# A change to a kernel

A Trainium2 kernel in raw Bass. Each change is traced through the code before it is run; then its result is given, and at the end why.

## The inputs

From the reference program:

~~~python
D_MODEL = 1024
BATCH = 1
SEQ = 256
DEPTH = 2
N_A_LAYERS = max(1, DEPTH // 2)
N_B_LAYERS = DEPTH - N_A_LAYERS
D_RNN = D_MODEL
N_RG_BLOCKS = 8
RG_BW = D_RNN // N_RG_BLOCKS
CONV_WIDTH = 4
RG_C = 8.0
N_HEADS = 8
HEAD_DIM = 128
D_ATTN = N_HEADS * HEAD_DIM
MOBA_BLOCK = 256
MOBA_TOPK = 3
Q_CHUNK = 64
ROPE_THETA = 10000.0
EPS = 1e-6
NEG_INF = -1e30
kernel_name = "hawk_moba_yoco_hybrid"
_drawn_inputs = setup_inputs
def setup_inputs(seed: int = 0) -> dict:
    key = jax.random.key(seed)
    ks = jax.random.split(key, 24)
    f32 = jnp.float32
    nA, nB = N_A_LAYERS, N_B_LAYERS
    def nrm(k, shape, scale):
        return jax.random.normal(k, shape, f32) * scale
    x = jax.random.normal(ks[0], (BATCH, SEQ, D_MODEL), f32)
    a_norm = 1.0 + nrm(ks[1], (nA, D_MODEL), 0.02)
    a_in_w = nrm(ks[2], (nA, D_MODEL, 2 * D_RNN), D_MODEL ** -0.5)
    a_conv_w = nrm(ks[3], (nA, CONV_WIDTH, D_RNN), CONV_WIDTH ** -0.5)
    a_conv_b = nrm(ks[4], (nA, D_RNN), 0.02)
    a_r_w = nrm(ks[5], (nA, N_RG_BLOCKS, RG_BW, RG_BW), RG_BW ** -0.5)
    a_r_b = nrm(ks[6], (nA, D_RNN), 0.02)
    a_i_w = nrm(ks[7], (nA, N_RG_BLOCKS, RG_BW, RG_BW), RG_BW ** -0.5)
    a_i_b = nrm(ks[8], (nA, D_RNN), 0.02)
    a_c = jax.random.uniform(ks[9], (nA, D_RNN), f32, 0.9, 0.999)
    a_base = a_c ** (1.0 / RG_C)
    a_lambda = jnp.log(a_base) - jnp.log1p(-a_base)
    a_out_w = nrm(ks[10], (nA, D_RNN, D_MODEL), D_RNN ** -0.5)
    kv_norm = 1.0 + nrm(ks[11], (D_MODEL,), 0.02)
    kv_w = nrm(ks[12], (D_MODEL, 2 * D_ATTN), D_MODEL ** -0.5)
    k_norm = 1.0 + nrm(ks[13], (HEAD_DIM,), 0.02)
    b_norm = 1.0 + nrm(ks[14], (nB, D_MODEL), 0.02)
    b_in_w = nrm(ks[15], (nB, D_MODEL, 2 * D_ATTN), D_MODEL ** -0.5)
    q_norm = 1.0 + nrm(ks[16], (nB, HEAD_DIM), 0.02)
    b_out_w = nrm(ks[17], (nB, D_ATTN, D_MODEL), D_ATTN ** -0.5)
    return {"x": x, "a_norm": a_norm, "a_in_w": a_in_w, "a_conv_w": a_conv_w, "a_conv_b": a_conv_b,
            "a_r_w": a_r_w, "a_r_b": a_r_b, "a_i_w": a_i_w, "a_i_b": a_i_b, "a_lambda": a_lambda,
            "a_out_w": a_out_w, "kv_norm": kv_norm, "kv_w": kv_w, "k_norm": k_norm,
            "b_norm": b_norm, "b_in_w": b_in_w, "q_norm": q_norm, "b_out_w": b_out_w}
def setup_inputs(seed=0):
    import zlib
    import numpy as np
    out = dict(_drawn_inputs(seed))
    spreads = {}
    factors = {'a_norm': 6.02,
     'a_r_b': 8.0,
     'a_i_b': 8.0,
     'kv_norm': 8.0,
     'k_norm': 8.0,
     'b_norm': 8.0,
     'q_norm': 8.0}
    for name, (base, spread) in spreads.items():
        noise = np.random.default_rng([zlib.crc32(name.encode()), seed]).standard_normal(out[name].shape)
        drawn = base * np.exp(spread * noise) if base else spread * noise
        out[name] = __import__('jax').numpy.asarray(drawn.astype(out[name].dtype))
    for name, factor in factors.items():
        out[name] = (out[name] * factor).astype(out[name].dtype)
    return out
~~~

## The kernel

This version passes the check below. Parts that the changes do not touch are left out, as marked.

~~~python
from contextlib import ExitStack
import concourse.bass as bass
from concourse import mybir
P = 128
F32 = mybir.dt.float32
F32R = mybir.dt.float32r
BF16 = mybir.dt.bfloat16
ALU = mybir.AluOpType
ACT = mybir.ActivationFunctionType
AX_X = mybir.AxisListType.X
EPS = 1e-6
NEG_INF = -1e30
RG_C = 8.0
VECTORS = ["conv_w0", "conv_w1", "conv_w2", "conv_w3", "conv_b", "r_b", "i_b", "lambda", "a_norm", "kv_norm", "b_norm"]
def hybrid_trunk(nc, xT, x, in_w, r_w, i_w, a_out_w, kv_w, b_in_w, b_out_w, vectors, head_norms, rope_cs, identity, y):
    D, S = xT.shape
    KT = D // P
    TT = S // P
    NB = r_w.shape[0]
    CH = 512
    UK = 2
    UPC = KT // UK
    DH = P
    H = D // DH
    HG = CH // DH
# ... lines 26 to 34 left out
    CHUNKS += [(cols(b_out_w, c), None) for c in range(2)]
    KINDS = ["k", "q", "v", "k", "q", "v", "g", "g"]
# ... lines 37 to 66 stand in the diff
        def sem(name):
            return ctx.enter_context(nc.semaphore(name))
        raw = sb("raw", [P, RAW, UK, CH])
        w_hi = sb("w_hi", [P, WR, KT, CH], F32R)
        w_lo = sb("w_lo", [P, WR, KT, CH], F32R)
        act_hi = sb("act_hi", [P, KT, S], F32R)
        act_lo = sb("act_lo", [P, KT, S], F32R)
        mix_hi = sb("mix_hi", [P, KT, S], F32R)
        mix_lo = sb("mix_lo", [P, KT, S], F32R)
        buf = [sb(f"buf{n}", [P, KT * S]) for n in range(5)]
        scratch = sb("scratch", [P, 2560])
        rope_t = sb("rope_t", [P, 4, TT, DH])
# ... lines 79 to 81 left out
        ones = sb("ones", [P, P])
        head_norm = sb("head_norm", [P, 2, DH])
        rope_b = sb("rope_b", [P, TT * CH])
        vec = sb("vec", [P, len(VECTORS), KT])
        lru = sb("lru", [P, 8, KT])
        small = sb("small", [P, 160])
# ... lines 88 to 91 left out
        xT_sb, decay = ch3(buf[0]), ch3(buf[0])
        conv, mix = ch3(buf[1]), ch3(buf[1])
        rgate, state = ch3(buf[2]), ch3(buf[2])
        normed, igate = ch3(buf[3]), ch3(buf[3])
        square, drive = ch3(buf[4]), ch3(buf[4])
        ms0, y0, t0, rstd0 = (buf[2][:, n * S:(n + 1) * S] for n in range(4))
# ... lines 98 to 102 left out
        att = [tok3(buf[1])[:, 1], tok3(buf[1])[:, 0]]
        att = [r.rearrange("p (t c) -> p t c", t=TT) for r in att]
# ... lines 105 to 108 left out
        sq_sb = scratch[:, 0:CH]
        swap_sb = scratch[:, CH:2 * CH]
        tg = scratch[:, 0:2 * CH].rearrange("p (r c) -> p r c", r=2)
        prob = scratch[:, 1024:1024 + 768].rearrange("p (r c) -> p r c", r=2)
        probT = scratch[:, 1792:1792 + 768].rearrange("p (r c) -> p r c", r=2)
        def V(name):
            return vec[:, VECTORS.index(name), :]
        decay_half, decay_neg, rb_half, ib_half = lru[:, 0, :], lru[:, 1, :], lru[:, 2, :], lru[:, 3, :]
        ssq = small[:, 0:4].rearrange("p (t d) -> p t d", t=TT)
        ms1, rstd1, rhalf1, nt1 = (small[:, 4 + 2 * n:6 + 2 * n] for n in range(4))
        ssk = small[:, 12:20]
        msk, nyk, ntk = small[:, 20:28], small[:, 28:36], small[:, 36:44]
# ... lines 121 to 126 left out
        bank = [ctx.enter_context(nc.psum_tensor(f"bank{n}", [P, 512], F32)) for n in range(8)]
        xT_in = [sem(f"xT_in{n}") for n in range(UPC)]
        x_in, vec_in, gate_w_in, table_in, ident_in = (sem(n) for n in ("x_in", "vec_in", "gate_w_in", "table_in", "ident_in"))
# ... lines 130 to 135 left out
        squared, stat_done, ms0_done, y0_done, rstd0_done = (sem(n) for n in ("squared", "stat_done", "ms0_done", "y0_done", "rstd0_done"))
        h_done_s, hhi_done, hlo_done = sem("normed_done"), sem("normed_hi"), sem("normed_lo")
        x_done, ri_done, g_done = sem("x_done"), sem("ri_done"), sem("g_done")
        tap0_done, conv_done = sem("tap0_done"), sem("conv_done")
        gates_done, decay_done = sem("gates_done"), sem("decay_done")
        ix_done, a2_done, w_done, m_done = (sem(n) for n in ("ix_done", "a2_done", "w_done", "m_done"))
        b_done, scan_done, tg_done, gs_done, mix_done = (sem(n) for n in ("b_done", "scan_done", "tg_done", "gs_done", "mix_done"))
        mhi_done, mlo_done = sem("mix_hi_done"), sem("mix_lo_done")
        o_done, x1_done, x1sq_done = sem("out_a_done"), sem("x1_done"), sem("x1sq_done")
# ... lines 145 to 151 stand in the diff
        pv_done, on_done = sem("pv_done"), sem("on_done")
        tgb_done, og_done, ot_done = sem("tgb_done"), sem("og_done"), sem("ot_done")
        f_done, y_done = sem("f_done"), sem("y_done")
        gate_read, add_done = sem("gate_read"), sem("add_done")
        dve_step = sem("dve_step")
        def acc_free(n):
# ... lines 158 to 160 left out
            kind = KINDS[m // 2]
# ... lines 162 to 182 left out
        def _(sp):
            def load(u):
                if u >= RAW:
                    sp.wait_ge(lo_done, u - RAW + 1)
# ... lines 187 to 196 stand in the diff
            sp.dma_start(iw, i_w.rearrange("n i j -> i n j")).then_inc(gate_w_in, 16)
            load(RAW - 1)
            sp.dma_start(ident[:, :], identity).then_inc(ident_in, 16)
            for n in range(4):
                sp.dma_start(rope_t[:, n], rope_cs[n % 2]).then_inc(table_in, 16)
            for n in range(2):
                sp.dma_start(head_norm[:, n], head_norms[n, :].partition_broadcast(P)).then_inc(table_in, 16)
# ... lines 204 to 213 left out
        def heads(ap):
            return ap.rearrange("p (h d) -> p h d", d=DH)
# ... lines 216 to 224 left out
        def _(pool):
# ... lines 226 to 242 left out
        def _(act):
            def split_hi(u):
# ... lines 245 to 251 left out
                else:
                    for k in range(UK):
                        last = nc.scalar.activation(w_hi[:, c % WR, k0 + k, :], raw[:, u % RAW, k], ACT.Copy,
                                                    scale=V(gamma)[:, k0 + k:k0 + k + 1])
                    last.then_inc(hi_done, 1)
            def inv_sqrt(ready, count, ms, out, done):
                act.wait_ge(ready, count)
                nc.scalar.activation(out, ms, ACT.Ln).then_inc(done, 1)
                act.wait_ge(done, 2 * count - 1)
                nc.scalar.activation(out, out, ACT.Exp, scale=-0.5).then_inc(done, 1)
            nc.scalar.preload_act_table_set("natural_log_exp_and_others")
            act.wait_ge(lam_abs, 1)
            nc.scalar.activation(lru[:, 5, :], lru[:, 4, :], ACT.Exp, scale=-1.0).then_inc(lam_exp, 1)
            for n in range(UPC):
                act.wait_ge(xT_in[n], 16)
                nc.scalar.activation(square[:, n * UK:(n + 1) * UK, :], xT_sb[:, n * UK:(n + 1) * UK, :],
                                     ACT.Square).then_inc(squared, 1)
            split_hi(0)
            inv_sqrt(ms0_done, 1, ms0, y0, y0_done)
            split_hi(1)
            nc.scalar.preload_act_table_set("exp_and_others")
# ... lines 273 to 280 stand in the diff
                if b == 0:
                    act.wait_ge(lru_made, 1)
                nc.scalar.activation(rgate[:, b, :], pri[:, 0:S], ACT.Tanh, scale=0.5, bias=rb_half[:, b:b + 1]).then_inc(gates_done, 1)
                nc.scalar.activation(igate[:, b, :], pri[:, S:2 * S], ACT.Tanh, scale=0.5, bias=ib_half[:, b:b + 1]).then_inc(gates_done, 1)
                act.wait_ge(gates_done, 2 * b + 1)
                nc.scalar.activation(decay[:, b, :], rgate[:, b, :], ACT.Exp, scale=decay_half[:, b:b + 1],
# ... lines 287 to 292 stand in the diff
            def x1T_hi(i):
                t, d = i % TT, i // TT
                act.wait_ge(xt_done, i + 1)
                nc.scalar.activation(act_hi[:, 4 * d:4 * d + 4, t * P:(t + 1) * P], heads(turn_bank("x1T", i)[:, :]),
                                     ACT.Copy).then_inc(xhi_done, 1)
            for b in range(NB):
                act.wait_ge(x_done, b + 1)
                nc.scalar.activation(conv[:, b, :], bank[b % 4][:, 0:S], ACT.Identity, scale=V("conv_w3")[:, b:b + 1],
                                     bias=V("conv_b")[:, b:b + 1]).then_inc(tap0_done, 1)
# ... lines 302 to 307 stand in the diff
                nc.scalar.activation(drive[:, 2 * p:2 * p + 2, :], drive[:, 2 * p:2 * p + 2, :], ACT.Sqrt, scale=0.25).then_inc(m_done, 1)
            nc.scalar.preload_act_table_set("exp_and_others")
            for b in range(NB):
# ... lines 311 to 317 stand in the diff
            mix_part_hi(NB // 2 - 1)
            nc.scalar.preload_act_table_set("natural_log_exp_and_others")
            for i in range(4):
                t, d = i % TT, i // TT
                act.wait_ge(x1_done, i + 1)
# ... lines 323 to 334 stand in the diff
                    i = 2 * kq + t
                    act.wait_ge(t_done, i + 1)
                    nc.scalar.activation(dst[:, HG * (kq // 2):HG * (kq // 2 + 1), t * P:(t + 1) * P],
                                         heads(turn_bank("kqT", i)[:, :]), ACT.Copy).then_inc(tcopy_done, 1)
            def exps(h):
                act.wait_ge(nb_done, h + 1)
                if h >= 2:
                    act.wait_ge(pt_done, h - 1)
                sc = bank[6 + h % 2]
                nc.scalar.activation(prob[:, h % 2, 0:P], sc[:, 0:P], ACT.Exp, scale=q_scale[:, 0, h:h + 1],
                                     bias=nbias[:, 0, h:h + 1], accum_out=psum_l[:, h, 0:1])
                nc.scalar.activation(prob[:, h % 2, P:3 * P], sc[:, P:3 * P], ACT.Exp, scale=q_scale[:, 1, h:h + 1],
                                     bias=nbias[:, 1, h:h + 1], accum_out=psum_l[:, h, 1:2]).then_inc(p_done, 1)
            def oT_hi(i):
                t, g = i % TT, i // TT
                act.wait_ge(ot_done, i + 1)
# ... lines 351 to 357 stand in the diff
                    m = seen["k"]
# ... lines 359 to 367 stand in the diff
                else:
                    m = seen["g"]
                    seen["g"] += 1
                    if m == 0:
                        act.wait_ge(kq_done, 4)
# ... lines 373 to 392 stand in the diff
            def step(ins):
                steps[0] += 1
                ins.then_inc(dve_step, 1)
                dve.wait_ge(dve_step, steps[0])
            def split_lo(u):
                c, k0 = u // UPC, (u % UPC) * UK
                dve.wait_ge(hi_done, u + 1)
                gamma = CHUNKS[c][1]
                if gamma is None:
                    nc.vector.tensor_tensor(w_lo[:, c % WR, k0:k0 + UK, :], raw[:, u % RAW], w_hi[:, c % WR, k0:k0 + UK, :].bitcast(F32),
                                            ALU.subtract).then_inc(lo_done, 1)
                else:
                    for k in range(UK):
                        last = nc.vector.scalar_tensor_tensor(w_lo[:, c % WR, k0 + k, :], raw[:, u % RAW, k], V(gamma)[:, k0 + k:k0 + k + 1],
                                                              w_hi[:, c % WR, k0 + k, :].bitcast(F32), ALU.mult, ALU.subtract)
# ... lines 408 to 416 stand in the diff
            nc.vector.tensor_tensor(mag, V("lambda"), neg, ALU.max).then_inc(lam_abs, 1)
            step(nc.vector.tensor_scalar(rb_half, V("r_b"), 0.5, None, ALU.mult))
            step(nc.vector.tensor_scalar(ib_half, V("i_b"), 0.5, None, ALU.mult))
            dve.wait_ge(lam_exp, 1)
            step(nc.vector.tensor_scalar(q, e, 2.0, None, ALU.add))
            step(nc.vector.reciprocal(s_, q))
# ... lines 423 to 428 left out
            step(nc.vector.tensor_scalar(neg, neg, 0.0, -RG_C / 2, ALU.max, ALU.mult))
            step(nc.vector.scalar_tensor_tensor(decay_half, q, -RG_C, neg, ALU.mult, ALU.add))
            nc.vector.tensor_scalar(decay_neg, decay_half, -1.0, None, ALU.mult).then_inc(lru_made, 1)
            dve.wait_ge(stat_done, 1)
            nc.vector.tensor_scalar(ms0, bank[6][:, 0:S], 1.0 / D, EPS, ALU.mult, ALU.add).then_inc(ms0_done, 1)
            split_lo(0)
# ... lines 435 to 449 stand in the diff
                for back in (1, 2, 3):
                    if back > 1:
                        dve.wait_ge(conv_done, 3 * b + back - 1)
                    nc.vector.scalar_tensor_tensor(conv[:, b, back:S], px[:, 0:S - back], V(f"conv_w{3 - back}")[:, b:b + 1],
                                                   conv[:, b, back:S], ALU.mult, ALU.add).then_inc(conv_done, 1)
# ... lines 455 to 462 stand in the diff
                dve.wait_ge(m_done, b // 2 + 1)
                dve.wait_ge(ix_done, b + 1)
# ... lines 465 to 467 left out
                nc.vector.tensor_tensor_scan(state[:, b, :], decay[:, b, :], igate[:, b, :], 0.0, ALU.mult, ALU.add).then_inc(scan_done, 1)
# ... lines 469 to 478 left out
            for b in range(NB):
                convolve(b)
                split_lo(UPC + b)
# ... lines 482 to 491 stand in the diff
            mix_part_lo(NB // 2 - 1)
            def x1T_lo(i):
                t, d = i % TT, i // TT
                dve.wait_ge(xhi_done, i + 1)
                nc.vector.tensor_tensor(act_lo[:, 4 * d:4 * d + 4, t * P:(t + 1) * P], heads(turn_bank("x1T", i)[:, :]),
                                        act_hi[:, 4 * d:4 * d + 4, t * P:(t + 1) * P].bitcast(F32), ALU.subtract).then_inc(xlo_done, 1)
            dve.wait_ge(scan_done, NB)
            for i in range(4):
                t, d = i % TT, i // TT
                dve.wait_ge(o_done, i + 1)
                if i == 0:
# ... lines 503 to 511 stand in the diff
            nc.vector.tensor_scalar(ms1, ms1, 1.0 / D, EPS, ALU.mult, ALU.add).then_inc(ms1_done, 1)
            dve.wait_ge(ms1_done, 1)
# ... lines 514 to 532 stand in the diff
                        last = nc.vector.tensor_tensor(heads(slot[:, t]), heads(slot[:, t]),
                                                       n3[:, t].unsqueeze(2).to_broadcast([P, HG, DH]), ALU.mult)
                    last.then_inc(kq_done, 1)
                else:
                    g = kq // 2
# ... lines 538 to 543 stand in the diff
                nc.vector.reduce_max(smax[:, 0, h:h + 1], sc[:, 0:P], AX_X)
                step(nc.vector.reduce_max(smax[:, 1, h:h + 1], sc[:, P:3 * P], AX_X))
                nc.vector.tensor_tensor(nbias[:, :, h], smax[:, :, h], q_nscale[:, :, h], ALU.mult).then_inc(nb_done, 1)
            def probT_copy(h):
                dve.wait_ge(pt_done, h + 1)
                if h >= 2:
                    dve.wait_ge(pv_done, h - 1)
                nc.vector.tensor_copy(probT[:, h % 2], turn_bank("pT", h)[:, 0:3 * P]).then_inc(ptc_done, 1)
            def attend(u):
                g, h0 = 2 * u // HG, 2 * u % HG
                dve.wait_ge(pv_done, 2 * u + 2)
                step(nc.vector.reciprocal(recip_l[:, 2 * u:2 * u + 2, :], psum_l[:, 2 * u:2 * u + 2, :]))
                for hh in range(2):
                    last = nc.vector.tensor_tensor(att[g][:, :, (h0 + hh) * DH:(h0 + hh + 1) * DH],
                                                   bank[3][:, hh * 2 * P:(hh + 1) * 2 * P].rearrange("p (t d) -> p t d", t=TT),
                                                   recip_l[:, 2 * u + hh, :].unsqueeze(2).to_broadcast([P, TT, DH]), ALU.mult)
                last.then_inc(on_done, 1)
            def oT_lo(i):
                t, g = i % TT, i // TT
                dve.wait_ge(mhi_done, NB // 2 + i + 1)
# ... lines 564 to 622 stand in the diff
                nc.vector.tensor_tensor(y_sb[:, i], bank[(16 + i) % 3][:, :], x1[:, t, d * CH:(d + 1) * CH], ALU.add).then_inc(y_done, 1)
            oT_lo(3)
            for i in range(4):
                residual(i)
        @block.tensor
        def _(pe):
            def product(out, a_hi, a_lo, w, start, stop):
# ... lines 630 to 632 left out
            def weights_ready(c, k):
# ... lines 634 to 644 stand in the diff
                for k in range(KT):
# ... lines 646 to 652 left out
                    last = nc.tensor.matmul(out, wl, act_hi[:, k, :], start=False, stop=(k == KT - 1))
# ... lines 654 to 677 left out
            def x1_turn(i):
                t, d = i % TT, i // TT
                out = turn_bank("x1T", i)
                pe.wait_ge(x1_done, i + 1)
                pe.wait_ge(*turn_free("x1T", i))
                if i == 0:
                    pe.wait_ge(ident_in, 16)
                for k in range(4):
                    last = nc.tensor.transpose(out[:, k * P:(k + 1) * P], x1[:, t, d * CH + k * P:d * CH + (k + 1) * P], ident[:, :])
                last.then_inc(xt_done, 1)
            for i in range(4):
                t, d = i % TT, i // TT
# ... lines 690 to 695 stand in the diff
                        pe.wait_ge(mlo_done, k // 2 + 1)
# ... lines 697 to 704 stand in the diff
                for t in range(TT):
                    i = 2 * kq + t
                    pe.wait_ge(*turn_free("kqT", i))
                    for h in range(HG):
                        last = nc.tensor.transpose(turn_bank("kqT", i)[:, h * P:(h + 1) * P], slot[:, t, h * DH:(h + 1) * DH], ident[:, :])
                    last.then_inc(t_done, 1)
            def scores(h):
                sc = bank[6 + h % 2]
                pe.wait_ge(tcopy_done, 4 * (h // HG + 1))
                if h == 0:
                    pe.wait_ge(const_made, 3)
                if h >= 2:
                    pe.wait_ge(p_done, h - 1)
                nc.tensor.matmul(sc[:, 0:P], queryT[:, h, 0:P], keyT[:, h, 0:P], start=True, stop=False)
                nc.tensor.matmul(sc[:, 0:P], ident_b[:, :], mask_b[:, :], start=False, stop=True)
                nc.tensor.matmul(sc[:, P:3 * P], queryT[:, h, P:2 * P], keyT[:, h, 0:2 * P], start=True, stop=False)
                nc.tensor.matmul(sc[:, 2 * P:3 * P], ident_b[:, :], mask_b[:, :], start=False, stop=True).then_inc(s_done, 1)
            def prob_turn(h):
                pe.wait_ge(p_done, h + 1)
                pe.wait_ge(*turn_free("pT", h))
                for i in range(3):
                    last = nc.tensor.transpose(turn_bank("pT", h)[:, i * P:(i + 1) * P], prob[:, h % 2, i * P:(i + 1) * P], ident[:, :])
                last.then_inc(pt_done, 1)
            def weighted_values(h):
# ... lines 729 to 735 left out
                pT = probT[:, h % 2]
                v = [value[:, t, h * DH:(h + 1) * DH] for t in range(TT)]
                nc.tensor.matmul(bank[3][:, at:at + P], pT[:, 0:P], v[0], start=True, stop=True)
                nc.tensor.matmul(bank[3][:, at + P:at + 2 * P], pT[:, P:2 * P], v[0], start=True, stop=False)
                nc.tensor.matmul(bank[3][:, at + P:at + 2 * P], pT[:, 2 * P:3 * P], v[1], start=False, stop=True).then_inc(pv_done, 1)
            def mix_turn(i):
                t, g = i % TT, i // TT
                pe.wait_ge(og_done, i + 1)
                pe.wait_ge(*turn_free("oT", i))
# ... lines 745 to 754 stand in the diff
                        pe.wait_ge(xlo_done, 2 * (k // 4) + t + 1)
# ... lines 756 to 779 stand in the diff
                        pe.wait_ge(mlo_done, NB // 2 + 2 * (k // 4) + t + 1)
# ... lines 781 to 788 stand in the diff
    import concourse.bacc as bacc
# ... lines 790 to 792 left out
    S, D = x.shape
    DH = a["k_norm"].shape[0]
    half = DH // 2
# ... lines 796 to 801 left out
    table = np.stack([np.concatenate([cos, cos], 1), np.concatenate([-sin, sin], 1)]).astype(np.float32)
# ... lines 803 to 817 left out
~~~

## The check

Each version is built for the chip and then run in the instruction-level simulator with its race detector on. The run must end, and the outputs must be finite and agree with the reference within bounds. A version can fail by a data race, a semaphore race, a deadlock, NaN or inf, wrong values, a read of memory that it has not written, or a refusal by the build. The simulator fills memory that was never written with NaN and refuses most reads of bytes that still belong to an earlier tile.

## Change 1, to the kernel above

~~~diff
--- before.py
+++ after.py
@@ -37,30 +37,31 @@
     HALF = [0, 0, 0, 1, 1, 1, 0, 1]
     C_OUT_A, C_B, C_OUT_B = 4, 6, 14
     NU = len(CHUNKS) * UPC
+    WARM_1, WARM_2 = 14, 14
     RAW = 4
     WR = 3
-    HI_IN_G = [[12, 13], [14, 15], [16], [17], [18], [19], [20, 21], [22, 23]]
-    HI_IN_O = [[24, 25], [26, 27], [28, 29], [30, 31]]
-    TAIL = {1: [("rms", 0)], 3: [("rms", 1)], 7: [("rms", 2)], 9: [("rms", 3)]}
-    PE_B = {n: [] for n in range(16)}
-    PE_B.update({3: [("kqT", 0)], 4: [("kqT", 1)], 5: [("scores", 0), ("scores", 1)],
-                 6: [("pT", 0), ("pT", 1), ("scores", 2), ("scores", 3)],
-                 7: [("pv", 0), ("pv", 1), ("pT", 2), ("pT", 3)], 8: [("pv", 2), ("pv", 3)],
-                 9: [("kqT", 2)], 10: [("kqT", 3)], 11: [("scores", 4), ("scores", 5)],
-                 12: [("pT", 4), ("pT", 5), ("scores", 6), ("scores", 7)],
-                 13: [("pv", 4), ("pv", 5), ("pT", 6), ("pT", 7)], 14: [("pv", 6), ("pv", 7), ("oT", 0)],
-                 15: [("oT", 1), ("oT", 2)]})
-    EXTRA_ACT = {3: [("kqT", 0)], 4: [("kqT", 1)], 5: [("exp", 0), ("exp", 1)], 6: [("exp", 2), ("exp", 3)],
-                 9: [("kqT", 2)], 10: [("kqT", 3)], 11: [("exp", 4), ("exp", 5)], 12: [("exp", 6), ("exp", 7)],
-                 14: [("oT", 0)], 15: [("oT", 1), ("oT", 2)]}
-    EXTRA_DVE = {5: [("max", 0), ("max", 1)], 6: [("probT", 0), ("probT", 1), ("max", 2), ("max", 3)],
-                 7: [("attend", 0), ("probT", 2), ("probT", 3)], 8: [("attend", 1)],
-                 11: [("max", 4), ("max", 5)], 12: [("probT", 4), ("probT", 5), ("max", 6), ("max", 7)],
-                 13: [("attend", 2), ("probT", 6), ("probT", 7)], 14: [("oT", 0)], 15: [("oT", 1), ("oT", 2)]}
-    SPLITS = {n: [("split", 32 + 2 * n + m) for m in range(2)] for n in range(16)}
-    ACT_B = [TAIL.get(n, []) + SPLITS[n] + EXTRA_ACT.get(n, []) for n in range(16)]
-    DVE_B = [TAIL.get(n, []) + SPLITS[n] + EXTRA_DVE.get(n, []) for n in range(16)]
-    DVE_B_FIRST = [[("attend", 3)] if n == 14 else [] for n in range(16)]
+    SPLIT_G = [[13], [14], [15], [16], [17], [18], [19], [20]]
+    SPLIT_O = [[21, 22, 23], [24, 25, 26], [27, 28], [29, 30, 31]]
+    PE_B = {(3, 4): ["kqT 0"], (5, 0): ["kqT 1"], (5, 4): ["scores 0"], (5, 7): ["scores 1"],
+            (6, 3): ["pT 0"], (6, 5): ["scores 2"], (7, 0): ["pT 1", "pv 0"], (7, 4): ["scores 3", "pv 1"],
+            (8, 0): ["pT 2"], (8, 4): ["pT 3", "pv 2"], (9, 0): ["pv 3"], (9, 4): ["kqT 2"],
+            (11, 0): ["kqT 3"], (11, 4): ["scores 4"], (11, 6): ["scores 5"],
+            (12, 2): ["pT 4"], (12, 4): ["scores 6"], (12, 6): ["pT 5"],
+            (13, 0): ["pv 4", "scores 7"], (13, 3): ["pT 6", "pv 5"], (13, 6): ["pT 7", "pv 6"],
+            (14, 1): ["pv 7"], (14, 3): ["oT 0"], (14, 6): ["oT 1"], (15, 6): ["oT 2"], (16, 5): ["oT 3"]}
+    ACT_B = ["out 32", "out 33 rms:0", "out 34 kqT:0", "out 35 rms:1", "out 36 kqT:1 37 38 exp:0",
+             "out exp:1 39 40 41 42 exp:2", "out 43 exp:3", "out 44 rms:2", "out 45 46 kqT:2", "out 47 rms:3",
+             "out 48 kqT:3 49 50 51 exp:4", "out exp:5 52 53 54 exp:6", "out 55 exp:7 56", "out 57 oT:0 58",
+             "out oT:1 59 60 oT:2", "out 61 oT:3 62 63"]
+    DVE_B = ["out 32", "out ms:0 33 norm:0", "out 34", "out ms:1 35 norm:1", "36 37 38 max:0",
+             "max:1 39 40 probT:0 41 42 max:2", "out probT:1 43 max:3", "out ms:2 attend:0 probT:2 44 norm:2 probT:3",
+             "out attend:1 45 46", "out ms:3 47 norm:3", "48 49 50 51 max:4", "max:5 52 53 probT:4 54 max:6",
+             "probT:5 out gate:0 max:7 55 attend:2 probT:6 56", "probT:7 out gate:1 57 attend:3 oT:0 58",
+             "out gate:2 oT:1 59 60 oT:2", "out gate:3 61 oT:3 62 63"]
+    def steps_of(text):
+        for word in text.split():
+            name, _, arg = word.partition(":")
+            yield ("split", int(name)) if name.isdigit() else (name, int(arg) if arg else None)
     with ExitStack() as ctx:
         def sb(name, shape, dt=F32):
             return ctx.enter_context(nc.sbuf_tensor(name, shape, dt))
@@ -145,7 +146,7 @@
         xt_done, xhi_done, xlo_done = sem("x1T_done"), sem("x1T_hi"), sem("x1T_lo")
         ms1_done, y1_done, rstd1_done = sem("ms1_done"), sem("y1_done"), sem("rstd1_done")
         u_done = sem("u_done")
-        sq_done, ss_done, cos_done, kq_done = sem("sq_done"), sem("ss_done"), sem("cos_done"), sem("kq_done")
+        sq_done, cos_done, kq_done = sem("sq_done"), sem("cos_done"), sem("kq_done")
         msk_done, yk_done, rk_done = sem("msk_done"), sem("yk_done"), sem("rk_done")
         t_done, tcopy_done, v_done = sem("kqT_done"), sem("kqT_copied"), sem("v_done")
         s_done, nb_done, p_done, pt_done, ptc_done = (sem(n) for n in ("s_done", "nb_done", "p_done", "pt_done", "pt_copied"))
@@ -187,10 +188,10 @@
                 w, _ = CHUNKS[u // UPC]
                 k0 = (u % UPC) * UK * P
                 sp.dma_start(raw[:, u % RAW], w[k0:k0 + UK * P, :].rearrange("(k p) c -> p k c", p=P)).then_inc(raw_in[u % RAW], 16)
+            sp.dma_start(vec[:, :, :], vectors).then_inc(vec_in, 16)
             xT_v = xT.rearrange("(k p) s -> p k s", p=P)
             for n in range(UPC):
                 sp.dma_start(xT_sb[:, n * UK:(n + 1) * UK, :], xT_v[:, n * UK:(n + 1) * UK, :]).then_inc(xT_in[n], 16)
-            sp.dma_start(vec[:, :, :], vectors).then_inc(vec_in, 16)
             for u in range(RAW - 1):
                 load(u)
             sp.dma_start(rw, r_w.rearrange("n i j -> i n j")).then_inc(gate_w_in, 16)
@@ -273,8 +274,8 @@
             for n in range(NB // 2):
                 act.wait_ge(h_done_s, 2 * n + 2)
                 nc.scalar.activation(act_hi[:, 2 * n:2 * n + 2, :], normed[:, 2 * n:2 * n + 2, :], ACT.Copy).then_inc(hhi_done, 1)
-            split_hi(2)
-            split_hi(3)
+                if n in (0, 1):
+                    split_hi(2 + n)
             def gates(b):
                 pri = bank[4 + b % 2]
                 act.wait_ge(ri_done, b + 1)
@@ -287,6 +288,8 @@
                                      bias=decay_half[:, b:b + 1]).then_inc(decay_done, 1)
                 nc.scalar.activation(drive[:, b, :], rgate[:, b, :], ACT.Tanh, scale=decay_neg[:, b:b + 1],
                                      bias=decay_neg[:, b:b + 1]).then_inc(decay_done, 1)
+                act.wait_ge(decay_done, 2 * b + 2)
+                nc.scalar.activation(rgate[:, b, :], decay[:, b, :], ACT.Square).then_inc(a2_done, 1)
             def mix_part_hi(p):
                 act.wait_ge(mix_done, 2 * p + 2)
                 nc.scalar.activation(mix_hi[:, 2 * p:2 * p + 2, :], mix[:, 2 * p:2 * p + 2, :], ACT.Copy).then_inc(mhi_done, 1)
@@ -302,6 +305,7 @@
                 split_hi(UPC + b)
                 if b >= 1:
                     gates(b - 1)
+            split_hi(3 * UPC)
             gates(NB - 1)
             for p in range(NB // 2):
                 act.wait_ge(w_done, 2 * p + 2)
@@ -311,7 +315,7 @@
                 act.wait_ge(g_done, b + 1)
                 act.wait_ge(ix_done, b + 1)
                 nc.scalar.activation(mix[:, b, :], bank[b % 4][:, 0:S], ACT.Tanh, scale=0.5).then_inc(tg_done, 1)
-                for u in HI_IN_G[b]:
+                for u in SPLIT_G[b]:
                     split_hi(u)
                 if b % 2 == 0 and b:
                     mix_part_hi(b // 2 - 1)
@@ -323,12 +327,12 @@
                 if i >= 1:
                     act.wait_ge(x1sq_done, i)
                 nc.scalar.activation(sq_sb, x1[:, t, d * CH:(d + 1) * CH], ACT.Square, accum_out=ssq[:, t, d:d + 1]).then_inc(x1sq_done, 1)
-                if i < 3:
-                    x1T_hi(i)
-                for u in HI_IN_O[i]:
+                for u in SPLIT_O[i][:1]:
+                    split_hi(u)
+                x1T_hi(i)
+                for u in SPLIT_O[i][1:]:
                     split_hi(u)
             inv_sqrt(ms1_done, 1, ms1, rstd1, y1_done)
-            x1T_hi(3)
             def kqT_copy(kq):
                 dst = (keyT, queryT)[kq % 2]
                 for t in range(TT):
@@ -351,7 +355,7 @@
                 nc.scalar.activation(mix_hi[:, HG * g:HG * (g + 1), t * P:(t + 1) * P], heads(turn_bank("oT", i)[:, :]),
                                      ACT.Copy).then_inc(mhi_done, 1)
             seen = {"k": 0, "v": 0, "g": 0}
-            for n in range(16):
+            def way_out(n):
                 t, kind, acc = n % TT, KINDS[n // TT], bank[n % 3]
                 act.wait_ge(u_done, n + 1)
                 if kind in "kq":
@@ -359,9 +363,13 @@
                     seen["k"] += 1
                     if n == 0:
                         act.wait_ge(rstd1_done, 1)
-                    if m >= 1:
-                        act.wait_ge(ss_done, m)
-                    nc.scalar.activation(sq_sb, acc[:, :], ACT.Square, scale=rstd1[:, t:t + 1]).then_inc(sq_done, 1)
+                    if t == 0 and m:
+                        act.wait_ge(msk_done, m // 2)
+                    for h in range(HG):
+                        if m or h:
+                            act.wait_ge(sq_done, HG * m + h)
+                        nc.scalar.activation(sq_sb[:, 0:DH], acc[:, h * DH:(h + 1) * DH], ACT.Square, scale=rstd1[:, t:t + 1],
+                                             accum_out=ssk[:, HG * t + h:HG * t + h + 1]).then_inc(sq_done, 1)
                 elif kind == "v":
                     nc.scalar.activation(value[:, t, HALF[n // TT] * CH:(HALF[n // TT] + 1) * CH], acc[:, :], ACT.Copy,
                                          scale=rstd1[:, t:t + 1]).then_inc(v_done, 1)
@@ -373,20 +381,13 @@
                     if m >= 2:
                         act.wait_ge(og_done, m - 1)
                     nc.scalar.activation(tg[:, m % 2], acc[:, :], ACT.Tanh, scale=rhalf1[:, t:t + 1]).then_inc(tgb_done, 1)
-                for what, arg in ACT_B[n]:
-                    if what == "split":
-                        split_hi(arg)
-                    elif what == "rms":
-                        inv_sqrt(msk_done, arg + 1, msk, nyk, yk_done)
-                        if arg == 3:
-                            nc.scalar.preload_act_table_set("exp_and_others")
-                    elif what == "kqT":
-                        kqT_copy(arg)
-                    elif what == "exp":
-                        exps(arg)
-                    elif what == "oT":
-                        oT_hi(arg)
-            oT_hi(3)
+            def rms(kq):
+                inv_sqrt(msk_done, kq + 1, msk, nyk, yk_done)
+                if kq == 3:
+                    nc.scalar.preload_act_table_set("exp_and_others")
+            for n in range(16):
+                for what, arg in steps_of(ACT_B[n]):
+                    {"out": lambda _: way_out(n), "split": split_hi, "rms": rms, "kqT": kqT_copy, "exp": exps, "oT": oT_hi}[what](arg)
         @block.vector
         def _(dve):
             steps = [0]
@@ -408,9 +409,8 @@
                     last.then_inc(lo_done, 1)
             def refine(y, ms, t, out):
                 step(nc.vector.tensor_tensor(t, y, y, ALU.mult))
-                step(nc.vector.tensor_tensor(t, t, ms, ALU.mult))
-                step(nc.vector.tensor_scalar(t, t, -0.5, 1.5, ALU.mult, ALU.add))
-                return nc.vector.tensor_tensor(out, y, t, ALU.mult)
+                step(nc.vector.scalar_tensor_tensor(t, t, -0.5, ms, ALU.mult, ALU.mult))
+                return nc.vector.scalar_tensor_tensor(out, t, 1.5, y, ALU.add, ALU.mult)
             dve.wait_ge(vec_in, 16)
             neg, mag, e, s_, s2, q = (lru[:, n, :] for n in (6, 4, 5, 0, 1, 7))
             step(nc.vector.tensor_scalar(neg, V("lambda"), -1.0, None, ALU.mult))
@@ -435,15 +435,19 @@
             dve.wait_ge(y0_done, 2)
             refine(y0, ms0, t0, rstd0).then_inc(rstd0_done, 1)
             dve.wait_ge(rstd0_done, 1)
-            for k in range(KT):
-                nc.vector.scalar_tensor_tensor(normed[:, k, :], xT_sb[:, k, :], V("a_norm")[:, k:k + 1], rstd0,
-                                               ALU.mult, ALU.mult).then_inc(h_done_s, 1)
+            def normalise(n):
+                for k in (2 * n, 2 * n + 1):
+                    nc.vector.scalar_tensor_tensor(normed[:, k, :], xT_sb[:, k, :], V("a_norm")[:, k:k + 1], rstd0,
+                                                   ALU.mult, ALU.mult).then_inc(h_done_s, 1)
+            normalise(0)
             for n in range(KT // 2):
+                if n + 1 < KT // 2:
+                    normalise(n + 1)
                 dve.wait_ge(hhi_done, n + 1)
                 nc.vector.tensor_tensor(act_lo[:, 2 * n:2 * n + 2, :], normed[:, 2 * n:2 * n + 2, :],
                                         act_hi[:, 2 * n:2 * n + 2, :].bitcast(F32), ALU.subtract).then_inc(hlo_done, 1)
-            for u in range(1, UPC):
-                split_lo(u)
+                if n + 1 < UPC:
+                    split_lo(n + 1)
             def convolve(b):
                 px = bank[b % 4]
                 dve.wait_ge(tap0_done, b + 1)
@@ -455,8 +459,6 @@
             def gate_products(b):
                 dve.wait_ge(gates_done, 2 * b + 2)
                 nc.vector.scalar_tensor_tensor(igate[:, b, :], igate[:, b, :], 1.0, conv[:, b, :], ALU.add, ALU.mult).then_inc(ix_done, 1)
-                dve.wait_ge(decay_done, 2 * b + 2)
-                nc.vector.tensor_tensor(rgate[:, b, :], decay[:, b, :], decay[:, b, :], ALU.mult).then_inc(a2_done, 1)
                 dve.wait_ge(a2_done, b + 1)
                 nc.vector.scalar_tensor_tensor(drive[:, b, :], rgate[:, b, :], 1.0, drive[:, b, :], ALU.add, ALU.mult).then_inc(w_done, 1)
             def recur(b):
@@ -482,10 +484,11 @@
                 if b >= 1:
                     gate_products(b - 1)
             gate_products(NB - 1)
+            split_lo(3 * UPC)
             for b in range(NB):
                 recur(b)
                 gate_mix(b)
-                for u in HI_IN_G[b]:
+                for u in SPLIT_G[b]:
                     split_lo(u)
                 if b % 2 == 0 and b:
                     mix_part_lo(b // 2 - 1)
@@ -503,9 +506,10 @@
                     dve.wait_ge(x_in, 16)
                 nc.vector.tensor_tensor(x1[:, t, d * CH:(d + 1) * CH], bank[i][:, :], x_sb[:, t, d * CH:(d + 1) * CH],
                                         ALU.add).then_inc(x1_done, 1)
-                if i < 3:
-                    x1T_lo(i)
-                for u in HI_IN_O[i]:
+                for u in SPLIT_O[i][:1]:
+                    split_lo(u)
+                x1T_lo(i)
+                for u in SPLIT_O[i][1:]:
                     split_lo(u)
             dve.wait_ge(x1sq_done, 4)
             step(nc.vector.tensor_tensor(ms1, ssq[:, :, 0], ssq[:, :, 1], ALU.add))
@@ -514,19 +518,17 @@
             dve.wait_ge(y1_done, 2)
             step(refine(rstd1, ms1, nt1, rstd1))
             nc.vector.tensor_scalar(rhalf1, rstd1, 0.5, None, ALU.mult).then_inc(rstd1_done, 1)
-            x1T_lo(3)
             def per_head(ap):
                 return ap.unsqueeze(3).to_broadcast([P, TT, HG, DH])
             def norm_rope(kq):
                 slot = roped[kq % 2]
-                dve.wait_ge(ss_done, 2 * kq + 2)
-                nc.vector.tensor_scalar(msk, ssk, 1.0 / DH, EPS, ALU.mult, ALU.add).then_inc(msk_done, 1)
                 dve.wait_ge(msk_done, kq + 1)
                 dve.wait_ge(yk_done, 2 * kq + 2)
                 step(refine(nyk, msk, ntk, nyk))
                 y3 = nyk.rearrange("p (t h) -> p t h", t=TT)
                 n3 = ntk.rearrange("p (t h) -> p t h", t=TT)
                 r1 = rstd1.unsqueeze(2).to_broadcast([P, TT, HG])
+                dve.wait_ge(add_done, 2 * kq + 2)
                 if kq % 2 == 0:
                     step(nc.vector.tensor_tensor(n3, y3, r1, ALU.mult))
                     for t in range(TT):
@@ -538,6 +540,9 @@
                     step(nc.vector.scalar_tensor_tensor(q_scale[:, :, HG * g:HG * (g + 1)], y3, SCALE, r1, ALU.mult, ALU.mult))
                     nc.vector.tensor_scalar(q_nscale[:, :, HG * g:HG * (g + 1)], q_scale[:, :, HG * g:HG * (g + 1)], -1.0, None,
                                             ALU.mult).then_inc(kq_done, 1)
+            def mean_square(kq):
+                dve.wait_ge(sq_done, 2 * HG * (kq + 1))
+                nc.vector.tensor_scalar(msk, ssk, 1.0 / DH, EPS, ALU.mult, ALU.add).then_inc(msk_done, 1)
             def maxima(h):
                 sc = bank[6 + h % 2]
                 dve.wait_ge(s_done, h + 1)
@@ -564,59 +569,46 @@
                 nc.vector.tensor_tensor(mix_lo[:, HG * g:HG * (g + 1), t * P:(t + 1) * P], heads(turn_bank("oT", i)[:, :]),
                                         mix_hi[:, HG * g:HG * (g + 1), t * P:(t + 1) * P].bitcast(F32), ALU.subtract).then_inc(mlo_done, 1)
             seen = {"k": 0, "g": 0}
-            for n in range(16):
+            def way_out(n):
                 t, kind, acc = n % TT, KINDS[n // TT], bank[n % 3]
-                for what, arg in DVE_B_FIRST[n]:
-                    if what == "attend":
-                        attend(arg)
                 if kind in "kq":
                     m = seen["k"]
                     seen["k"] += 1
                     kq = m // 2
                     slot = roped[kq % 2]
                     table = 2 * (kq % 2)
+                    half = DH // 2
                     if m == 0:
                         dve.wait_ge(table_made, 4)
-                    dve.wait_ge(sq_done, m + 1)
+                    else:
+                        dve.wait_ge(add_done, m)
+                    dve.wait_ge(sq_done, HG * (m + 1))
                     if kq >= 2:
                         dve.wait_ge(t_done, 2 * (kq - 1))
-                    if m >= 1:
-                        dve.wait_ge(add_done, m)
                     nc.vector.tensor_tensor(heads(slot[:, t]), heads(acc[:, :]),
                                             rope_t[:, table, t].unsqueeze(1).to_broadcast([P, HG, DH]), ALU.mult)
-                    half = DH // 2
-                    for a, b_ in ((0, half), (half, 0)):
-                        last = nc.vector.tensor_tensor(heads(swap_sb)[:, :, a:a + half], heads(acc[:, :])[:, :, b_:b_ + half],
-                                                       rope_t[:, table + 1, t, a:a + half].unsqueeze(1).to_broadcast([P, HG, half]), ALU.mult)
+                    for to, fro in ((0, half), (half, 0)):
+                        last = nc.vector.tensor_tensor(heads(swap_sb)[:, :, to:to + half], heads(acc[:, :])[:, :, fro:fro + half],
+                                                       rope_t[:, table + 1, t, to:to + half].unsqueeze(1).to_broadcast([P, HG, half]), ALU.mult)
                     last.then_inc(cos_done, 1)
-                    nc.vector.tensor_reduce(ssk[:, HG * t:HG * (t + 1)], heads(sq_sb), AX_X, ALU.add).then_inc(ss_done, 1)
                     dve.wait_ge(cos_done, m + 1)
                     nc.vector.tensor_tensor(slot[:, t], slot[:, t], swap_sb, ALU.add).then_inc(add_done, 1)
-                    if t == 1:
-                        dve.wait_ge(add_done, m + 1)
-                elif kind == "g":
+                else:
                     m = seen["g"]
                     seen["g"] += 1
                     g = HALF[n // TT]
                     dve.wait_ge(tgb_done, m + 1)
                     nc.vector.scalar_tensor_tensor(tg[:, m % 2], tg[:, m % 2], 1.0, acc[:, :], ALU.add, ALU.mult).then_inc(gate_read, 1)
-                    dve.wait_ge(gate_read, m + 1)
-                    dve.wait_ge(on_done, 2 * (g + 1))
-                    nc.vector.scalar_tensor_tensor(att[g][:, t], tg[:, m % 2], rhalf1[:, t:t + 1], att[g][:, t],
-                                                   ALU.mult, ALU.mult).then_inc(og_done, 1)
-                for what, arg in DVE_B[n]:
-                    if what == "split":
-                        split_lo(arg)
-                    elif what == "rms":
-                        norm_rope(arg)
-                    elif what == "max":
-                        maxima(arg)
-                    elif what == "probT":
-                        probT_copy(arg)
-                    elif what == "attend":
-                        attend(arg)
-                    elif what == "oT":
-                        oT_lo(arg)
+            def gate_attention(m):
+                t, g = m % TT, m // TT
+                dve.wait_ge(gate_read, m + 1)
+                dve.wait_ge(on_done, 2 * (g + 1))
+                nc.vector.scalar_tensor_tensor(att[g][:, t], tg[:, m % 2], rhalf1[:, t:t + 1], att[g][:, t],
+                                               ALU.mult, ALU.mult).then_inc(og_done, 1)
+            for n in range(16):
+                for what, arg in steps_of(DVE_B[n]):
+                    {"out": lambda _: way_out(n), "split": split_lo, "ms": mean_square, "norm": norm_rope, "max": maxima,
+                     "probT": probT_copy, "attend": attend, "gate": gate_attention, "oT": oT_lo}[what](arg)
             def residual(i):
                 t, d = i % TT, i // TT
                 dve.wait_ge(f_done, i + 1)
@@ -634,11 +626,15 @@
                 if k % UK == 0:
                     pe.wait_ge(lo_done, UPC * c + k // UK + 1)
             pe.wait_ge(const_made, 1)
+            for _ in range(WARM_1):
+                nc.tensor.matmul(bank[7][:, 0:P], ones[:, :], ones[:, :], start=True, stop=True)
             for k in range(KT):
                 if k % UK == 0:
                     pe.wait_ge(squared, k // UK + 1)
                 last = nc.tensor.matmul(bank[6][:, 0:S], ones[:, :], square[:, k, :], start=(k == 0), stop=(k == KT - 1))
             last.then_inc(stat_done, 1)
+            for _ in range(WARM_2):
+                nc.tensor.matmul(bank[7][:, 0:P], ones[:, :], ones[:, :], start=True, stop=True)
             def channels(c, b, done, first):
                 cols_ = slice((b % 4) * P, (b % 4 + 1) * P)
                 out = bank[b % 4][:, 0:S]
@@ -690,6 +686,8 @@
                 c = C_OUT_A + d
                 pe.wait_ge(gs_done, 4 + i + 1)
                 for k in range(KT):
+                    if k == 2 and i >= 1:
+                        x1_turn(i - 1)
                     if t == 0:
                         weights_ready(c, k)
                     if i == 0 and k % 2 == 0:
@@ -697,8 +695,6 @@
                     last = product(bank[i][:, :], mix_hi[:, k, t * P:(t + 1) * P], mix_lo[:, k, t * P:(t + 1) * P],
                                    (w_hi[:, c % WR, k, :], w_lo[:, c % WR, k, :]), k == 0, k == KT - 1)
                 last.then_inc(o_done, 1)
-                if i >= 1:
-                    x1_turn(i - 1)
             def kq_turn(kq):
                 slot = roped[kq % 2]
                 pe.wait_ge(kq_done, kq + 1)
@@ -745,10 +741,18 @@
                 for h in range(HG):
                     last = nc.tensor.transpose(turn_bank("oT", i)[:, h * P:(h + 1) * P], att[g][:, t, h * DH:(h + 1) * DH], ident[:, :])
                 last.then_inc(ot_done, 1)
+            small = {"kqT": kq_turn, "scores": scores, "pT": prob_turn, "pv": weighted_values, "oT": mix_turn}
+            def beside(n, k):
+                for text in PE_B.get((n, k), []):
+                    name, arg = text.split()
+                    small[name](int(arg))
             for n in range(16):
                 t, c = n % TT, C_B + n // TT
                 pe.wait_ge(*acc_free(n))
                 for k in range(KT):
+                    if (n, k) == (0, 2):
+                        x1_turn(3)
+                    beside(n, k)
                     if t == 0:
                         weights_ready(c, k)
                     if n < 2 and k % 4 == 0:
@@ -756,24 +760,12 @@
                     last = product(bank[n % 3][:, :], act_hi[:, k, t * P:(t + 1) * P], act_lo[:, k, t * P:(t + 1) * P],
                                    (w_hi[:, c % WR, k, :], w_lo[:, c % WR, k, :]), k == 0, k == KT - 1)
                 last.then_inc(u_done, 1)
-                if n == 0:
-                    x1_turn(3)
-                for what, arg in PE_B[n]:
-                    if what == "kqT":
-                        kq_turn(arg)
-                    elif what == "scores":
-                        scores(arg)
-                    elif what == "pT":
-                        prob_turn(arg)
-                    elif what == "pv":
-                        weighted_values(arg)
-                    elif what == "oT":
-                        mix_turn(arg)
             for i in range(4):
                 t, d = i % TT, i // TT
                 c = C_OUT_B + d
                 pe.wait_ge(*(acc_free(16 + i) if i < 3 else (y_done, 1)))
                 for k in range(KT):
+                    beside(16 + i, k)
                     if t == 0:
                         weights_ready(c, k)
                     if i < 2 and k % 4 == 0:
@@ -781,8 +773,6 @@
                     last = product(bank[(16 + i) % 3][:, :], mix_hi[:, k, t * P:(t + 1) * P], mix_lo[:, k, t * P:(t + 1) * P],
                                    (w_hi[:, c % WR, k, :], w_lo[:, c % WR, k, :]), k == 0, k == KT - 1)
                 last.then_inc(f_done, 1)
-                if i == 0:
-                    mix_turn(3)
     return nc
 def kernel(**inputs):
     import numpy as np
~~~

### Trace

1. The hunks, in order.
   - Constants: `WARM_1, WARM_2 = 14, 14`; new schedules `SPLIT_G`, `SPLIT_O`, `PE_B`, `ACT_B`, `DVE_B`.
   - `ss_done` is dropped.
   - The `vec` DMA is issued before `xT`.
   - ACT: `split_hi(2)` and `split_hi(3)` move into the normed loop; the square of `decay` into `rgate` moves to ACT; `split_hi(12)` moves earlier; `x1T_hi` moves.
   - ACT `way_out`: one Square per head with `accum_out` into `ssk`.
   - DVE: `refine` is fused, `normalise` is pipelined, `mean_square` and `gate_attention` are separate steps, and the reduce is removed.
   - PE: warm matmuls on bank 7; small work is interleaved inside accumulations through `beside`.

2. Unit coverage. With `UPC` = 4 there are 64 units. Both engines run 0..3, 4..11, 12, then `SPLIT_G` 13..20, `SPLIT_O` 21..31, and the lists 32..63. Each unit occurs once and in ascending order, so `hi_done` and `lo_done` keep meaning "u+1". Both lists have 16 entries. DVE has no `out` at 4, 5, 10, 11, which are the "v" trips, so its two-way kind test is complete.

3. Start of the kernel. Could pipelined `normalise` block? DVE issues parts 0 and 1, then waits `hhi_done` 1. ACT needs `h_done_s` 2, so it runs and then does `split_hi(2)`. DVE's `split_lo(1)` needs `hi_done` 2, reached earlier. The last trip, n=3, has neither normalise nor split. The read of `normed` is ordered through ACT's `hhi_done`. ACT's early use of `vec` follows `lam_abs`, which DVE signals after `vec_in`.

4. `refine`: t = y², then t·(-0.5)·ms, then (t+1.5)·y. This equals y(1.5-0.5·ms·y²), the old value. Each intermediate is inside `step`, so the DVE read-after-write is waited for, as the Trainium skill's Vector page requires.

5. `a2_done` on ACT. Does DVE lose the order on `drive` when its `decay_done` wait goes? ACT runs `act.wait_ge(decay_done, 2 * b + 2)` before Square, so both the Exp and the Tanh that reads `rgate` are complete. DVE's `a2_done` b+1 therefore implies `drive` is written. It still waits `gates_done` 2b+2 for `igate`.

6. Warm matmuls. `ones` follows `const_made` 1. They write bank 7 columns 0..127 with `start=True`; the statistic is in bank 6, a separate zero region. No printed reader takes bank 7 until `scores(1)`, itself a start matmul.

7. Output of block A. x1_turn(i-1) now sits at k=2 of product i.
   - i=1 needs no weights. ACT i=0 runs 21, x1T_hi(0), 22, 23, and PE reaches the turn on `x1_done` 1.
   - i=2 needs unit 20 at k=0, already split. Its turn(1) precedes the wait for unit 21, itself done before x1T_lo(0).
   - i=3 is t=1 and needs no weights.
   - x1_turn(3) at (0,2) needs unit 24 and `xlo_done` 1 first. Unit 24 is split in trip 1 before x1T(1).
   - `xlo_done` 3 at n=0, k=4 comes from trip 2. No cycle appears.
   - `turn_bank` and `turn_free` are left out. The order of turns is unchanged: x1T, kqT 0-1, pT 0-3, kqT 2-3, pT 4-7, oT.

8. Squares and `ssk`. At m=0 ACT issues h=0..3, raising `sq_done` to 4; before each later Square it waits HG·m+h, so `sq_sb[:, 0:DH]` has no unordered overwrite. At m=1 it writes columns 4..7. DVE ms:0 waits 2·4·1 = 8. At m=2 ACT waits `msk_done` 1 before overwriting column 0; at m=6 it waits 3. The first Square follows the x1 squares through `ms1_done`. DVE's reads of `acc` wait HG·(m+1), so ACT and DVE do not meet in the bank. `acc_free` is left out.

9. `msk`, `nyk` and the slots. norm:0 waits `yk_done` 2 and `add_done` 2. ms:1 comes after norm:0 on DVE, whose reads of `nyk` are stepped; ACT's next Ln waits for `msk_done` 2. `swap_sb` is rewritten only after `add_done` m. A slot is reused at kq=2 after `t_done` 2 and at kq=3 after 4. The removed `add_done` wait at t == 1 is replaced by `add_done` 2kq+2 in `norm_rope`.

10. Deadlock, first half of block B.
   - ACT kqT:0 in trip 2 waits for PE (3,4). PE needs `kq_done` 1, from norm:0 in DVE trip 1, fed by rms:0 in ACT trip 1.
   - ACT trip 4 kqT:1 waits for (5,0), which needs norm:1 and rms:1 from trip 3.
   - (5,4) scores 0 needs `tcopy_done` 4. max:0, exp:0 and pT 0 at (6,3) follow.
   - n=6 at k=6 needs unit 39, which DVE does after max:1; scores 1 was at (5,7).
   - pv 0 at (7,0) needs probT:0, given after (6,3). scores 3 and pv 1 at (7,4) need exp:1 and probT:1. DVE reaches probT:1 after out(6), whose squares follow exp:2 on ACT; scores 2 was at (6,5).
   - pv 2 at (8,4) needs attend:0 and probT:2; both precede norm:2. probT:3 needs pT 3, issued before pv 2.

11. Deadlock, second half.
   - kqT 2 at (9,4) follows norm:2; kqT 3 at (11,0) follows norm:3. Unit 47 for n=10 is split before norm:3.
   - max:7 on DVE waits for scores 7 at (13,0), behind pv 4; that needs probT:4, given in DVE trip 11.
   - attend:2 needs pv 5 at (13,3), before pv 6 at (13,6), which needs attend:2 and probT:6 but comes later on PE. probT:7 needs pT 7, before pv 6.
   - attend:3 needs pv 7 at (14,1). oT:0 needs gate:0, done in trip 12. oT:2 at (15,6) needs gate:2 of trip 14.
   - Product 16 at k=4 wants `mlo_done` 7, oT:0..2 only. oT 3 at (16,5) wants gate:3, after u_done 16. Product 17 then gets 8.

12. Weight slots, `WR` = 3. Units 40..43 replace chunk 7 (u_done 4) and are taken in trips 5 and 6; unit 60 replaces chunk 13 (u_done 14) in trip 14. Every such producer is already past on PE. Raw slots need lo u-3; no ACT run outruns that across a mutual wait. `split_hi`'s reuse wait is left out.

13. Tails and names. `tg` at m=0 waits `kq_done` 4, after the last `swap_sb` use; at m=2 it waits `og_done` 1. gate:m waits `gate_read` m+1 and `on_done` 2(g+1), with g = m//2 equal to `HALF` for chunks 12..15. The dict `small` in the tensor function shadows the tensor only there, and the views were made outside. The lambdas are called within their own trip.

14. Weighing. No printed line yields a fault. The riskiest new access is the per-head accumulation into `ssk` over shared `sq_sb`, closed by `act.wait_ge(msk_done, m // 2)` and `act.wait_ge(sq_done, HG * m + h)`. What remains open is the hidden `acc_free`, `turn_free` and `split_hi` waits. The forecast is a pass.

Verdict before the run: it passes the check (chance of passing: 87 in 100).

### Result

The version failed with a data race.

~~~text
RaceCondition: Single-core race (core 0)
WRITE(mix_lo) without proper synchronization with prior op READ(mix_lo) which is PE instruction #1099, but this WRITE is only synchronized with PE instructions through #1075.
Prior Instruction I-2757 :  PE Matmult out=[dt.float32@bank2_set:[[512, 128], [1, 512]]] in=[dt.float32r@w_hi_set+10240:[[12288, 128], [1, 512]], dt.float32r@mix_lo_set+1152:[[2048, 128], [1, 128]]] start_tensor_calc=False stop_tensor_calc=False tile_size=(128, 128) tile_position=(0, 0) 
Current Instruction I-1438 : DVE TensorTensor wait:S[mix_hi_done]>=8 out=[dt.float32r@mix_lo_set+1152:[[2048, 128], [256, 4], [1, 128]]] in=[dt.float32@bank5_set:[[512, 128], [1, 512]], dt.float32@mix_hi_set+1152:[[2048, 128], [256, 4], [1, 128]]] op=AluOpType.subtract  update:S[mix_lo_done]++1
~~~

## Trying a fix

The DVE write waits for `mix_hi_done` 8, so it is `oT_lo(3)`: 4 + 3 + 1. Offset 1152 is k=4, t=1. The PE read goes to bank 2 with weights at +10240, slot 2 and k=4: chunk 14, output product i=1. The change put "oT:3" into the last entry of `DVE_B`, but `oT_lo(3)` before the residual loop stayed. The first copy raises `mlo_done` to 8 and lets the product read. The leftover copy finds `mhi_done` already 8 and rewrites the same bytes with no wait on PE instruction #1099. A repair must write this part once, before the product. Deleting the leftover does so; dropping the list entry would undo the new schedule. The old tail copies for ACT and PE, and those of `x1T(3)`, are gone.

~~~diff
--- before.py
+++ after.py
@@ -614,5 +614,4 @@
                 dve.wait_ge(f_done, i + 1)
                 nc.vector.tensor_tensor(y_sb[:, i], bank[(16 + i) % 3][:, :], x1[:, t, d * CH:(d + 1) * CH], ALU.add).then_inc(y_done, 1)
-            oT_lo(3)
             for i in range(4):
                 residual(i)
~~~

With the leftover gone, `oT_lo` runs once for each of 0 to 3 and `mlo_done` ends at 8, the largest count that a printed wait asks for. Product i=1 still gets its 8 from the list entry, so no deadlock follows. The residual steps keep their own `f_done` waits. A fault in the residual tail, or wrong values that the race hid, remains possible; the first looks unlikely because the reported write comes close to the end of the DVE program. Chance of passing: 92 in 100.

The patched version passed the check.

The pass confirms that the surplus call was the fault and that no other shows in this check; the patched version was not run on a chip. The patch cures it and gives up none of the new schedule. "A repair must write this part once" is too strong: by the printed waits, a repeat behind the last `residual` would also come after the reads, to no use.

## Why change 1 failed

A semaphore wait for at least a count orders only what led up to that count: a repeated call passes it at once, and that wait orders it after no later reader. The rule follows from `wait_ge` on a count that only rises. Before the change `oT_lo(3)` stood once on DVE, and the t=1 output product waited for its `mlo_done` 8. On a chip the repeat stores the same values if bank 5 still holds the oT turn, which is likely, so wrong numbers are unlikely.

The trace in hindsight. Step 11 is where it was missed: "oT 3 at (16,5) wants gate:3, after u_done 16. Product 17 then gets 8." It counted `mlo_done` from the list entries alone and never listed the remaining calls of `oT_lo`. Counting them gives 4 list entries plus the old call, so five increments and a final 9 where readers need 8. Step 2 checked that each split unit occurs once but did not do so for the other names in the lists.

The code showed it: the last hunk of change 1 on DVE ends inside `residual`, above the old call, and the printed kernel lines keep `oT_lo(3)` ahead of `for i in range(4):`, while `-            oT_hi(3)` and the removed `mix_turn(3)` stand as deletions.

Step 12 also has a slip: unit 60 belongs to chunk 15, which takes the slot of chunk 12 (15 and 12 agree modulo `WR` = 3), not of chunk 13; `u_done` 14 is the right count for chunk 12. In step 13 "chunks 12..15" should read trips 12..15, which are chunks 12 and 13. Step 14's "No printed line yields a fault" is false, since the printed `oT_lo(3)` does; its open points were not the cause.

To carry over. When a schedule moves calls into a list, count each call per engine, the lists plus every surviving direct call; a leftover repeat passes a wait already met and can overwrite data that another engine is reading.
